# Final phase: new division of the output norm scaling among ScalarE, GpSimd and VectorE, with new completion semaphores

A Trainium2 kernel in raw Bass, reviewed for correctness before it was run.

## The reference

~~~python
import math
import jax, jax.numpy as jnp
from jax import lax
import numpy as np
D_MODEL = 1024
BATCH = 1
SEQ = 256
DEPTH = 1
DEC_BATCH = 1
DEC_SEQ = 512
PAST_LEN = 128
GRID_W = 64
NA_WIDTH = D_MODEL // 2
NA_HEAD_DIM = 64
NA_HEADS = NA_WIDTH // NA_HEAD_DIM
NA_KH = 8
NA_KW = 16
NA_QB = 16
NA_KB = 32
RWKV_WIDTH = D_MODEL - NA_WIDTH
RWKV_HEAD_DIM = 64
RWKV_HEADS = RWKV_WIDTH // RWKV_HEAD_DIM
DECAY_LORA = 64
ICLR_LORA = 64
GATE_LORA = 128
RWKV_SPLITS = (RWKV_WIDTH, RWKV_WIDTH, RWKV_WIDTH, DECAY_LORA, DECAY_LORA, ICLR_LORA, ICLR_LORA, GATE_LORA)
RWKV_IN = sum(RWKV_SPLITS)
IN_WIDTH = 3 * NA_WIDTH + RWKV_IN
N_GROUPS = 4
EXPERTS_PER_GROUP = 8
N_EXPERTS = N_GROUPS * EXPERTS_PER_GROUP
EXPERT_HIDDEN = 512
TOP_K_IN_GROUP = 2
MOE_BLOCK = 256
NORM_EPS = 1e-6
LNX_EPS = 64e-5
MASK_VALUE = -1e30
kernel_name = 'hybrid_na_rwkv7_hmoe_encoder'
def rms_norm(x, g):
    xf = x.astype(jnp.float32)
    y = xf * lax.rsqrt(jnp.mean(xf * xf, axis=-1, keepdims=True) + NORM_EPS)
    return (y * g.astype(jnp.float32)).astype(x.dtype)
def _na_column_tables():
    nqb = GRID_W // NA_QB
    qcols = np.arange(GRID_W).reshape(nqb, NA_QB)
    band_start = np.clip(np.arange(nqb) * NA_QB - NA_KW // 2, 0, GRID_W - NA_KB)
    colidx = band_start[:, None] + np.arange(NA_KB)[None, :]
    win_start = np.clip(qcols - NA_KW // 2, 0, GRID_W - NA_KW)
    kc = colidx[:, None, :]
    valid = (kc >= win_start[..., None]) & (kc < win_start[..., None] + NA_KW)
    dxidx = np.clip(kc - qcols[..., None] + NA_KW - 1, 0, 2 * NA_KW - 2)
    return colidx.astype(np.int32), valid, dxidx.astype(np.int32)
def neighbourhood_attention(q, k, v, rpb):
    bsz, seq, _ = q.shape
    rows = seq // GRID_W
    kh = min(NA_KH, rows)
    nqb = GRID_W // NA_QB
    colidx, valid, dxidx = _na_column_tables()
    shp = (bsz, rows, GRID_W, NA_HEADS, NA_HEAD_DIM)
    q, k, v = q.reshape(shp), k.reshape(shp), v.reshape(shp)
    rpb_t = jnp.transpose(rpb[:, :, dxidx], (0, 2, 3, 1, 4)).astype(jnp.float32)
    col_mask = jnp.asarray(np.where(valid, 0.0, MASK_VALUE), jnp.float32)[:, :, None, :]
    colidx_j = jnp.asarray(colidx)
    scale = NA_HEAD_DIM ** -0.5
    def row_step(args):
        i, q_row = args
        rs = jnp.clip(i - kh // 2, 0, rows - kh)
        k_r = lax.dynamic_slice_in_dim(k, rs, kh, axis=1)[:, :, colidx_j]
        v_r = lax.dynamic_slice_in_dim(v, rs, kh, axis=1)[:, :, colidx_j]
        dy = rs + jnp.arange(kh) - i + (NA_KH - 1)
        bias = rpb_t[:, :, :, dy, :]
        qb = q_row.reshape(bsz, nqb, NA_QB, NA_HEADS, NA_HEAD_DIM)
        s = jnp.einsum('bnqhd,bmnkhd->bhnqmk', qb, k_r).astype(jnp.float32) * scale + bias + col_mask
        p = jax.nn.softmax(s.reshape(bsz, NA_HEADS, nqb, NA_QB, kh * NA_KB), axis=-1).reshape(s.shape)
        o = jnp.einsum('bhnqmk,bmnkhd->bnqhd', p.astype(v.dtype), v_r)
        return o.reshape(bsz, GRID_W, NA_WIDTH)
    out = lax.map(row_step, (jnp.arange(rows), jnp.moveaxis(q, 1, 0)))
    return jnp.moveaxis(out, 0, 1).reshape(bsz, seq, NA_WIDTH)
def token_shift(z, mu):
    prev = jnp.pad(z[:, :-1], ((0, 0), (1, 0), (0, 0)))
    nxt = jnp.pad(z[:, 1:], ((0, 0), (0, 1), (0, 0)))
    return z + mu[0] * (prev - z) + mu[1] * (nxt - z)
def wkv7_scan(r, w, k, v, a, b, reverse):
    bsz, seq, nh, n = r.shape
    def step(S, inp):
        r_t, w_t, k_t, v_t, a_t, b_t = inp
        sa = jnp.einsum('bhvk,bhk->bhv', S, a_t)
        S = S * w_t[:, :, None, :] + sa[..., None] * b_t[:, :, None, :] + v_t[..., None] * k_t[:, :, None, :]
        return S, jnp.einsum('bhvk,bhk->bhv', S, r_t)
    S0 = jnp.zeros((bsz, nh, n, n), jnp.float32)
    xs = tuple(jnp.moveaxis(t, 1, 0) for t in (r, w, k, v, a, b))
    _, ys = lax.scan(step, S0, xs, reverse=reverse)
    return jnp.moveaxis(ys, 0, 1)
def rwkv7_direction(rh, k, vh, kk, xw, xa, w0, w2, a0, a2, k_a, r_k, reverse):
    bsz, seq, _ = k.shape
    heads = lambda t: t.reshape(bsz, seq, RWKV_HEADS, RWKV_HEAD_DIM)
    logw = -jax.nn.softplus(-(w0 + jnp.tanh(xw) @ w2)) - 0.5
    decay = jnp.exp(-jnp.exp(logw))
    a = jax.nn.sigmoid(a0 + xa @ a2)
    kdh = heads(k * (1.0 + (a - 1.0) * k_a))
    wkv = wkv7_scan(rh, heads(decay), kdh, vh, -kk, kk * heads(a), reverse)
    bonus = jnp.sum(rh * kdh * r_k, axis=-1, keepdims=True) * vh
    return wkv, bonus
def rwkv7_bidirectional(z, mu, w0, w2, a0, a2, g2, k_k, k_a, r_k, lnx_g, lnx_b):
    bsz, seq, _ = z.shape
    heads = lambda t: t.reshape(bsz, seq, RWKV_HEADS, RWKV_HEAD_DIM)
    z = token_shift(z.astype(jnp.float32), mu.astype(jnp.float32))
    cuts = [int(c) for c in np.cumsum(RWKV_SPLITS)[:-1]]
    r, k, v, xw_f, xw_b, xa_f, xa_b, xg = jnp.split(z, cuts, axis=-1)
    g = jax.nn.sigmoid(xg) @ g2.astype(jnp.float32)
    kk = heads(k * k_k)
    kk = kk / jnp.maximum(jnp.sqrt(jnp.sum(kk * kk, axis=-1, keepdims=True)), 1e-12)
    rh, vh = heads(r), heads(v)
    wkv_f, bonus_f = rwkv7_direction(rh, k, vh, kk, xw_f, xa_f, w0[0], w2[0], a0[0], a2[0], k_a, r_k, False)
    wkv_b, bonus_b = rwkv7_direction(rh, k, vh, kk, xw_b, xa_b, w0[1], w2[1], a0[1], a2[1], k_a, r_k, True)
    wkv = wkv_f + wkv_b
    mean = jnp.mean(wkv, axis=-1, keepdims=True)
    var = jnp.mean(jnp.square(wkv - mean), axis=-1, keepdims=True)
    y = ((wkv - mean) * lax.rsqrt(var + LNX_EPS)).reshape(bsz, seq, RWKV_WIDTH) * lnx_g + lnx_b
    y = y + (bonus_f + bonus_b).reshape(bsz, seq, RWKV_WIDTH)
    return y * g
def hmoe(h, rg_w, rg_b, re_w, re_b, w1, w3, w2):
    bsz, seq, d = h.shape
    hf = h.reshape(-1, d)
    n_tok = hf.shape[0]
    pg = jax.nn.softmax((hf @ rg_w + rg_b).astype(jnp.float32), axis=-1)
    gsel = jnp.argmax(pg, axis=-1)
    gw = jnp.max(pg, axis=-1, keepdims=True)
    le = (hf @ re_w + re_b).astype(jnp.float32).reshape(n_tok, N_GROUPS, EXPERTS_PER_GROUP)
    le = jnp.take_along_axis(le, gsel[:, None, None], axis=1)[:, 0]
    top_p, top_i = lax.top_k(jax.nn.softmax(le, axis=-1), TOP_K_IN_GROUP)
    top_p = top_p / jnp.sum(top_p, axis=-1, keepdims=True)
    eid = (gsel[:, None] * EXPERTS_PER_GROUP + top_i).reshape(-1)
    wts = (gw * top_p).reshape(-1)
    tok = jnp.repeat(jnp.arange(n_tok, dtype=jnp.int32), TOP_K_IN_GROUP)
    n_slot = eid.shape[0]
    order = jnp.argsort(eid)
    se = eid[order]
    counts = jnp.bincount(eid, length=N_EXPERTS)
    start = jnp.cumsum(counts) - counts
    pcounts = (counts + MOE_BLOCK - 1) // MOE_BLOCK * MOE_BLOCK
    pend = jnp.cumsum(pcounts)
    pstart = pend - pcounts
    pos = pstart[se] + jnp.arange(n_slot) - start[se]
    n_blocks = -(-n_slot // MOE_BLOCK) + N_EXPERTS
    buf_tok = jnp.zeros((n_blocks * MOE_BLOCK,), jnp.int32).at[pos].set(tok[order])
    buf_w = jnp.zeros((n_blocks * MOE_BLOCK,), jnp.float32).at[pos].set(wts[order])
    block_exp = jnp.minimum(jnp.searchsorted(pend, jnp.arange(n_blocks) * MOE_BLOCK, side='right'), N_EXPERTS - 1)
    def block_step(args):
        t, e, wt = args
        xb = hf[t]
        hid = jax.nn.silu(xb @ w1[e]) * (xb @ w3[e])
        return (hid @ w2[e]) * wt[:, None].astype(hf.dtype)
    yb = lax.map(block_step, (buf_tok.reshape(n_blocks, MOE_BLOCK), block_exp, buf_w.reshape(n_blocks, MOE_BLOCK)))
    out = jnp.zeros_like(hf).at[buf_tok].add(yb.reshape(-1, d))
    return out.reshape(bsz, seq, d)
def encoder_layer(x, c, ada_w, ada_b, norm1_g, norm2_g, w_in, na_rpb, rwkv_mu, rwkv_w0, rwkv_w2,
                  rwkv_a0, rwkv_a2, rwkv_g2, rwkv_kk, rwkv_ka, rwkv_rk, rwkv_lnx_g, rwkv_lnx_b, w_out,
                  router_g_w, router_g_b, router_e_w, router_e_b, exp_w1, exp_w3, exp_w2):
    mod = (jax.nn.silu(c) @ ada_w + ada_b)[:, None, :]
    sh1, sc1, g1, sh2, sc2, g2 = jnp.split(mod, 6, axis=-1)
    h = rms_norm(x, norm1_g) * (1 + sc1) + sh1
    z = h @ w_in
    q_a, k_a, v_a, z_r = jnp.split(z, [NA_WIDTH, 2 * NA_WIDTH, 3 * NA_WIDTH], axis=-1)
    att = neighbourhood_attention(q_a, k_a, v_a, na_rpb)
    rec = rwkv7_bidirectional(z_r, rwkv_mu, rwkv_w0, rwkv_w2, rwkv_a0, rwkv_a2, rwkv_g2,
                              rwkv_kk, rwkv_ka, rwkv_rk, rwkv_lnx_g, rwkv_lnx_b).astype(x.dtype)
    x = x + g1 * (jnp.concatenate([att, rec], axis=-1) @ w_out)
    h = rms_norm(x, norm2_g) * (1 + sc2) + sh2
    x = x + g2 * hmoe(h, router_g_w, router_g_b, router_e_w, router_e_b, exp_w1, exp_w3, exp_w2)
    return x
def setup_inputs(seed: int = 0) -> dict:
    key = jax.random.key(seed)
    ks = jax.random.split(key, 32)
    nrm = lambda i, shape, s: jax.random.normal(ks[i], shape, jnp.float32) * s
    L, D = DEPTH, D_MODEL
    return {
        'x_prompt': nrm(0, (BATCH, SEQ, D), 1.0),
        'x_sample': nrm(1, (DEC_BATCH, DEC_SEQ, D), 1.0),
        'c_prompt': nrm(2, (BATCH, D), 1.0),
        'c_sample': nrm(3, (DEC_BATCH, D), 1.0),
        'ada_w': nrm(4, (L, D, 6 * D), 0.5 * D ** -0.5),
        'ada_b': nrm(5, (L, 6 * D), 0.02),
        'norm1_g': 1.0 + nrm(6, (L, D), 0.05),
        'norm2_g': 1.0 + nrm(7, (L, D), 0.05),
        'w_in': nrm(8, (L, D, IN_WIDTH), D ** -0.5),
        'na_rpb': nrm(9, (L, NA_HEADS, 2 * NA_KH - 1, 2 * NA_KW - 1), 0.1),
        'rwkv_mu': jax.random.uniform(ks[10], (L, 2, RWKV_IN), jnp.float32, 0.0, 0.5),
        'rwkv_w0': jax.random.uniform(ks[11], (L, 2, RWKV_WIDTH), jnp.float32, -6.5, -1.5),
        'rwkv_w2': nrm(12, (L, 2, DECAY_LORA, RWKV_WIDTH), 0.1 * DECAY_LORA ** -0.5),
        'rwkv_a0': nrm(13, (L, 2, RWKV_WIDTH), 0.1),
        'rwkv_a2': nrm(14, (L, 2, ICLR_LORA, RWKV_WIDTH), 0.1 * ICLR_LORA ** -0.5),
        'rwkv_g2': nrm(15, (L, GATE_LORA, RWKV_WIDTH), GATE_LORA ** -0.5),
        'rwkv_kk': 0.85 + nrm(16, (L, RWKV_WIDTH), 0.05),
        'rwkv_ka': 1.0 + nrm(17, (L, RWKV_WIDTH), 0.05),
        'rwkv_rk': nrm(18, (L, RWKV_HEADS, RWKV_HEAD_DIM), 0.1),
        'rwkv_lnx_g': 1.0 + nrm(19, (L, RWKV_WIDTH), 0.05),
        'rwkv_lnx_b': nrm(20, (L, RWKV_WIDTH), 0.02),
        'w_out': nrm(21, (L, D, D), D ** -0.5),
        'router_g_w': nrm(22, (L, D, N_GROUPS), D ** -0.5),
        'router_g_b': nrm(23, (L, N_GROUPS), 0.01),
        'router_e_w': nrm(24, (L, D, N_EXPERTS), D ** -0.5),
        'router_e_b': nrm(25, (L, N_EXPERTS), 0.01),
        'exp_w1': nrm(26, (L, N_EXPERTS, D, EXPERT_HIDDEN), D ** -0.5),
        'exp_w3': nrm(27, (L, N_EXPERTS, D, EXPERT_HIDDEN), D ** -0.5),
        'exp_w2': nrm(28, (L, N_EXPERTS, EXPERT_HIDDEN, D), EXPERT_HIDDEN ** -0.5),
        'final_g': 1.0 + nrm(29, (D,), 0.05),
    }
def reference(x_prompt, x_sample, c_prompt, c_sample, ada_w, ada_b, norm1_g, norm2_g, w_in, na_rpb,
              rwkv_mu, rwkv_w0, rwkv_w2, rwkv_a0, rwkv_a2, rwkv_g2, rwkv_kk, rwkv_ka, rwkv_rk,
              rwkv_lnx_g, rwkv_lnx_b, w_out, router_g_w, router_g_b, router_e_w, router_e_b,
              exp_w1, exp_w3, exp_w2, final_g):
    def trunk(x, c):
        for l in range(DEPTH):
            x = encoder_layer(x, c, ada_w[l], ada_b[l], norm1_g[l], norm2_g[l], w_in[l], na_rpb[l],
                              rwkv_mu[l], rwkv_w0[l], rwkv_w2[l], rwkv_a0[l], rwkv_a2[l], rwkv_g2[l],
                              rwkv_kk[l], rwkv_ka[l], rwkv_rk[l], rwkv_lnx_g[l], rwkv_lnx_b[l], w_out[l],
                              router_g_w[l], router_g_b[l], router_e_w[l], router_e_b[l],
                              exp_w1[l], exp_w3[l], exp_w2[l])
        return rms_norm(x, final_g)
    y_prompt = trunk(x_prompt, c_prompt)
    y_sample = trunk(x_sample, c_sample)
    return (y_prompt, y_sample)
_drawn_inputs = setup_inputs
def setup_inputs(seed=0):
    import zlib
    import numpy as np
    out = dict(_drawn_inputs(seed))
    spreads = {}
    factors = {'norm1_g': 3.697,
     'norm2_g': 2.914,
     'na_rpb': 8.0,
     'rwkv_w2': 8.0,
     'rwkv_a0': 7.772,
     'rwkv_a2': 7.573,
     'rwkv_kk': 3.478,
     'rwkv_ka': 3.449,
     'rwkv_lnx_g': 6.252,
     'rwkv_lnx_b': 24.076,
     'router_g_b': 8.0,
     'router_e_b': 6.728}
    for name, (base, spread) in spreads.items():
        noise = np.random.default_rng([zlib.crc32(name.encode()), seed]).standard_normal(out[name].shape)
        drawn = base * np.exp(spread * noise) if base else spread * noise
        out[name] = __import__('jax').numpy.asarray(drawn.astype(out[name].dtype))
    for name, factor in factors.items():
        out[name] = (out[name] * factor).astype(out[name].dtype)
    return out
~~~

## The kernel before

This version passed the check below.

Parts that the change does not touch are left out, as marked.

~~~python
from contextlib import ExitStack
import numpy as np
import concourse.bass as bass
import concourse.mybir as mybir
f32 = mybir.dt.float32
f16 = mybir.dt.float16
i32 = mybir.dt.int32
u32 = mybir.dt.uint32
ALU = mybir.AluOpType
ACT = mybir.ActivationFunctionType
AX = mybir.AxisListType.X
P = 128
D = 1024
KD = D // P
T_S, T_P = 512, 256
NT_S, NT_P = T_S // P, T_P // P
NT = NT_S + NT_P
TOK = NT * P
W = 512
HD = 64
NH = W // HD
NPAIR = NH // 2
GW = 64
QB, KB = 16, 32
NQB = GW // QB
NZ = 15
ZLORA = 12
NE, EPG, NG = 32, 8, 4
HID = 512
KH = HID // P
BLK = 64
MAX_OVER = 2 * TOK // BLK
NBLK = NE + MAX_OVER
EPS = 1e-6
LNX_EPS = 64e-5
DECAY = float(np.exp(-0.5))
BIG = 3.0e38
U_SCALE = 2048.0
C = 64
# ... lines 40 to 50 left out
def constants():
# ... lines 52 to 70 left out
    c["c_eye"] = np.tile(np.eye(C, dtype=np.float32), (2, 1))
    c["c_eye16"] = np.tile(np.eye(C, dtype=np.float16), (2, 1))
# ... lines 73 to 80 left out
    c["c_eps"] = np.tile(np.array([EPS, LNX_EPS], np.float32), (P, 1))
# ... lines 82 to 84 left out
    for kind, n in enumerate((0, 1, 3)):
# ... lines 86 to 90 left out
        mask[kind] = np.tile(np.where(ok, 0.0, -1e30), (8, 1))
    c["c_window"] = np.ascontiguousarray(mask.transpose(1, 0, 2))
    e = np.arange(NE, dtype=np.float32)
    c["c_expert"] = np.tile(e, (P, 1))
    c["c_fall8"] = np.tile(8.0 - np.arange(8, dtype=np.float32), (P, 1))
    c["c_first"] = np.tile(e * BLK, (P, 1))
# ... lines 97 to 107 left out
def build(nc, A, O, upto=7):
    ctx = ExitStack()
    with ctx:
        sems = {}
        def sem(name):
            if name not in sems:
                sems[name] = nc.alloc_semaphore(name=name)
            return sems[name]
        def dram(name, shape, dt=f32):
            return nc.dram_tensor(name, shape, dt, kind="Internal").ap()
        ARENA = 53200
        arena = ctx.enter_context(nc.sbuf_tensor("arena", [P, ARENA], f32))
# ... lines 120 to 125 left out
        psum = ctx.enter_context(nc.psum_tensor("bank", [P, 8 * 512], f32))[:, :]
# ... lines 127 to 151 left out
        NWIN = 3
# ... lines 153 to 173 left out
        ZCOL = 3 * W
# ... lines 175 to 177 left out
        NCHUNK = 6 * D // 512
        ring = [("ada", c) for c in range(NCHUNK)] + [("wv", 0)]
        TMOD = len(order) - (NCHUNK - 4)
# ... lines 181 to 228 left out
        def pool_phase1(pool):
            nc.gpsimd.memset(siluT, 0.0).then_inc(sem("silu_zero"), 1)
        def act_phase1(act):
            own = Own(act, sem("act_own"))
# ... lines 233 to 253 left out
            for i, (kind, c, _) in enumerate(order):
# ... lines 255 to 265 left out
                else:
                    if i == 0:
                        act.wait_ge(sem("mu_ready"), 1)
                    dst = lz[:, c - ZLORA, :] if c >= ZLORA else zs[i % 2]
                    if c < ZLORA and i >= 5:
                        act.wait_ge(sem("z_tr"), i - 4)
                    nc.scalar.mul(dst[:, 0:T_S], b0, mu[:, c, 2:3]).then_inc(sem("proj_act"), 1)
                    nc.scalar.mul(dst[:, T_S:TOK], b1[:, 0:T_P], mu[:, c, 2:3]).then_inc(sem("proj_act"), 1)
                    if c < ZLORA and i >= 4:
                        act_z_evac(act, i - 1)
                if i == 15:
# ... lines 277 to 301 left out
        def dve_phase1(dve):
# ... lines 303 to 335 left out
            for i, (kind, c, _) in enumerate(order):
# ... lines 337 to 347 left out
                nc.vector.scalar_tensor_tensor(dst[:, T_S:TOK - 1], b1[:, 1:T_P], mu[:, c, 1:2], dst[:, T_S:TOK - 1], ALU.mult, ALU.add).then_inc(sem("z_ready"), 1)
                if c < ZLORA and i >= 4:
                    dve_z_evac(dve, i - 1)
        def pe_phase1(pe):
            def mod(i, r):
# ... lines 353 to 355 left out
                for k in range(2):
                    for q in range(4):
                        nc.tensor.matmul(bank[i % 2][32 * q:32 * q + 32, :], siluT[:, 2 * q + k, :], adaw[r % 2][:, 2 * q + k, :],
                                         start=(k == 0), stop=(k == 1 and q > 0), tile_position=(0, 32 * q))
                nc.tensor.matmul(bank[i % 2][0:32, :], sel[0:1, 2, 0:32], adab[r % 2][0:1, :],
                                 start=False, stop=True).then_inc(sem("mod_mm"), 1)
# ... lines 362 to 421 left out
        GR = [T_S // GW, T_P // GW]
        TOFF = [0, T_S]
# ... lines 424 to 469 left out
        def pool_phase2(pool):
            for d in range(2):
                other = slice(64 - d * 64, 128 - d * 64)
                nc.gpsimd.memset(w_lora[other, 2 * d:2 * d + 2, :], 0.0).then_inc(sem("lora_zero"), 1)
            pool.wait_ge(sem("lora_zero"), 2)
            own = Own(pool, sem("pool_own2"))
            for t in range(NT):
                nc.gpsimd.tensor_tensor(kkn[:, t, :], rkv[:, 1, t, :], kk_row, ALU.mult).then_inc(sem("kk_raw"), 1)
                pool.wait_ge(sem("kk_raw"), t + 1)
                if t:
                    pool.wait_ge(sem("kk_sum"), t)
                nc.gpsimd.tensor_tensor(sq2, kkn[:, t, :], kkn[:, t, :], ALU.mult).then_inc(sem("kk_sq"), 1)
                if t:
                    bonus_terms(pool, own, t - 1)
            bonus_terms(pool, own, NT - 1)
        def bonus_terms(pool, own, t):
            pool.wait_ge(sem("key_ready"), t + 1)
            if t:
                pool.wait_ge(sem("bonus_read"), t)
            nc.gpsimd.tensor_tensor(bon, sg[:, t % 2, 0, 2, :], sg[:, t % 2, 1, 2, :], ALU.add).then_inc(sem("keys_added"), 1)
            pool.wait_ge(sem("keys_added"), t + 1)
            own.link(nc.gpsimd.tensor_tensor(bon, bon, rkv[:, 0, t, :], ALU.mult))
            nc.gpsimd.tensor_tensor(bon, bon, rk_row, ALU.mult).then_inc(sem("bonus_ready"), 1)
        def act_phase2(act):
            nc.scalar.activation(lz[:, 0, :], lz[:, 0, :], ACT.Tanh).then_inc(sem("lz_act"), 1)
# ... lines 495 to 564 left out
        NSC = 6
        AT, AO = 4, 6
# ... lines 567 to 569 left out
        NI = len(items)
        nmax, psum_row, pinv = (take(NI) for _ in range(3))
        assert top[0] <= at_lz + 3 * TOK
        KIND = [0, 1, 1, 2]
# ... lines 574 to 580 left out
        def pool_phase3(pool):
            for i, (g, n, h) in enumerate(items):
                nq, nk = GR[g] * QB, GR[g] * KB
                pool.wait_ge(sem("p_inv"), i + 1)
                nc.gpsimd.tensor_scalar(sc[i % NSC][0:nq, 0:nk], sc[i % NSC][0:nq, 0:nk], pinv[0:nq, i:i + 1], None, ALU.mult).then_inc(sem("p_ready"), 1)
        def act_phase3(act):
            for i in range(NI + AO):
# ... lines 588 to 593 left out
                if AT <= i < NI + AT:
# ... lines 595 to 599 left out
                    nc.scalar.copy(pT[j % 2][:, 0:n_t], bank[3 + j % 2][:, 0:n_t]).then_inc(sem("pT_ready"), 1)
                if i >= AO and (i - AO) % 2 == 1:
                    j = i - AO
                    g, n, h = items[j]
# ... lines 604 to 624 left out
        def pe_phase3(pe):
            for i in range(NI + AO):
# ... lines 627 to 644 left out
                if i >= AO:
# ... lines 646 to 649 left out
                    pe.wait_ge(sem("pT_ready"), j + 1)
                    if h == 0 and (g, n) != (0, 0):
                        pe.wait_ge(sem(f"band_in{g}{n}"), 16 * GR[g])
                    if j >= 4 and h % 2 == 0:
                        pe.wait_ge(sem("o_ready"), j // 2 - 1)
                    for s in range(2 - g):
# ... lines 656 to 683 left out
        STEPS = len(steps)
        N0 = 2 * NT_S
        fresh = (0, N0)
        SQ, XP = 5, 5
# ... lines 688 to 708 left out
        def pool_phase4(pool):
            own = Own(pool, sem("pool_own4"))
            for i in range(2):
                nc.gpsimd.memset(stp[i].rearrange("p d j c -> p (d j c)"), 0.0).then_inc(sem("zero4"), 1)
            pool.wait_ge(sem("consts4_in"), 80)
            def rows(k):
# ... lines 715 to 717 left out
                if k >= 3:
                    pool.wait_ge(sem("st_mm"), k - 2)
                last = own.done(nc.gpsimd.tensor_tensor(tb[:, 0], kkn[:, t, :], sgw[k % 2][:, 1, :], ALU.mult))
                pool.wait_ge(sem("exps"), 3 * k + 2)
                own.wait(last)
                nc.gpsimd.tensor_tensor(tb[:, 0], tb[:, 0], cinv, ALU.mult).then_inc(sem("btok_ready"), 1)
                nc.gpsimd.tensor_tensor(tb[:, 1], sgw[k % 2][:, 2, :], cinv, ALU.mult).then_inc(sem("ktok_ready"), 1)
                if k:
                    pool.wait_ge(sem("tr_mm"), 4 * k)
                nc.gpsimd.tensor_tensor(tok_r, rkv[:, 0, t, :], cin, ALU.mult).then_inc(sem("rtok_ready"), 1)
            def first_x(k):
                pool.wait_ge(sem("nt_ready"), k + 1)
                if k:
                    pool.wait_ge(sem("x_mm"), XP * (k - 1) + 1)
                e16 = eye16.unsqueeze(1).to_broadcast([P, NH, C])
                nc.gpsimd.tensor_tensor(xs[0].rearrange("p g j c -> p (g j) c"), nm[0].rearrange("p g j r c -> p (g j) r c")[:, :, 0, :],
                                        e16, ALU.add).then_inc(sem("x0_ready"), 1)
                la = Lb[k % 3].rearrange("p e j c -> p (e j) c")[:, :, 0:C]
                nc.gpsimd.tensor_tensor(la, la, eye.unsqueeze(1).to_broadcast([P, NH, C]), ALU.subtract).then_inc(sem("less_eye"), 1)
            rows(0)
            first_x(0)
            for n in range(STEPS):
# ... lines 740 to 742 left out
                if n == N0 + 1:
                    pool.wait_ge(sem("y_mean"), 1)
                    centre(nc.gpsimd, y_of(0), nrm4[:, 0:NT_S * NH]).then_inc(sem("y_centred"), 1)
                    v4, bon = v_of(0)
                    own.done(nc.gpsimd.tensor_tensor(v4, v4, bon, ALU.mult))
                if n == N0 + 3:
                    pool.wait_ge(sem("y_rstd"), 1)
                    scale_shift(nc.gpsimd, own, 0)
            pool.wait_ge(sem("y_ready"), STEPS)
            v4, bon = v_of(1)
            nc.gpsimd.tensor_tensor(v4, v4, bon, ALU.mult).then_inc(sem("v_bonus"), 1)
            pool.wait_ge(sem("row5_ready"), 12)
            pool.wait_ge(sem("sel5_in"), 32)
            for g in range(2):
                nc.gpsimd.tensor_tensor(ss_row[:, g, 1, :], ss_row[:, g, 1, :], n2_row, ALU.mult)
        def tiles_of(g):
            return slice(0, NT_S) if g == 0 else slice(NT_S, NT)
# ... lines 760 to 777 left out
        def act_phase4(act):
# ... lines 779 to 792 left out
            def bk_out(k, q):
                act.wait_ge(sem("tr_mm"), 4 * k + q + 1)
                if k and q == 0:
                    act.wait_ge(sem("L_mm"), 2 * k)
                nc.scalar.copy(bkT[:, q], bank[q].rearrange("p (j c) -> p j c", j=NPAIR)).then_inc(sem("bkT_ready"), 1)
# ... lines 798 to 1013 left out
        def pe_phase4(pe):
# ... lines 1015 to 1057 left out
            def square(n, l):
                was = nm[0] if l == 1 else nm[1 + (l - 1) % 2]
                for g in range(2):
                    if l == 1 and g == 0:
                        pe.wait_ge(sem("m0_ready"), n + 1)
                        pe.wait_ge(sem("nm_act"), SQ * n)
                    if l == 1 and g == 1:
                        pe.wait_ge(sem("nm_dve"), (SQ - 1) * n)
                    if l > 1 and (g == 0 or l == SQ):
                        pe.wait_ge(sem("nm_act"), SQ * n + l - 1)
                    if l > 1 and (g == 1 or l == SQ):
                        pe.wait_ge(sem("nm_dve"), (SQ - 1) * n + l - 1)
                    for j in range(NPAIR):
                        for half in HALF2:
# ... lines 1072 to 1076 left out
                            else:
                                at = (g * NPAIR + j) * C
                                ins = mm(bank[5][half, at:at + C], nt, m, g == 0 and j == 0)
                    if l < SQ or g == 1:
                        ins.then_inc(sem("sq_mm"), 1)
# ... lines 1082 to 1104 left out
            def through(m, L, q, src, crossed=0):
                for turn in range(2):
                    if turn and crossed:
                        pe.wait_ge(sem("crossed_mm"), crossed)
                    for j in range(NPAIR):
# ... lines 1110 to 1138 left out
            def advance(m):
                t, f, _ = steps[m]
                pe.wait_ge(sem("u1_ready"), m + 1)
                for j in range(NPAIR):
                    for q, src in ((0, u1), (1, rkv[:, 2, t, :])):
                        for s, half in enumerate(HALF2):
                            for e, out in enumerate(HALF2):
                                ins = mm(bank[2 + (f ^ s)][out, j * C:(j + 1) * C], tok_bk[m % 3][half, q, hcol(2 * j + e)], src[half, hcol(2 * j + e)],
                                         j == 0 and q == 0)
                ins.then_inc(sem("st_mm"), 1)
            def outcome(m):
# ... lines 1150 to 1217 left out
        top[0] = base5
        x2 = take(NT * D).rearrange("p (t d) -> p t d", t=NT)
        g2_row = take(2 * D).rearrange("p (g d) -> p g d", g=2)
        wts = take(NT * 2).rearrange("p (t k) -> p t k", k=2)
        pos_i = take(NT * 2).bitcast(i32).rearrange("p (t k) -> p t k", k=2)
        base6 = top[0]
        NSLOT = 3
        WEXP = 2 * KD * HID + KH * D
# ... lines 1226 to 1270 left out
        def sp_phase5(sp):
# ... lines 1272 to 1278 left out
            for t in range(NT):
                sp.dma_start(x2[:, t, :], x_tile[t]).then_inc(sem("x5_in"), 16)
            unused = y_dram[NE * BLK:, :].rearrange("(p s) (j n) -> p (s j) n", p=P, n=512)
            sp.dma_start(unused, zero.unsqueeze(1).to_broadcast([P, MAX_OVER * BLK // P * 2, 512])).then_inc(sem("unused_zero"), 16)
# ... lines 1283 to 1300 left out
        def pool_phase5(pool):
            nc.gpsimd.memset(zero, 0.0).then_inc(sem("zero5"), 1)
            pool.wait_ge(sem("slots_zero"), 16)
            pool.wait_ge(sem("consts5_in"), 16 * 10)
            pool.wait_ge(sem("pos_ready"), 1)
            for t in range(NT):
                for k in range(2):
                    nc.gpsimd.indirect_dma_start(slot_dram, bass.IndirectOffsetOnAxis(ap=pos_i.bitcast(u32)[:, t, k:k + 1], axis=0),
                                                 token_i[:, t:t + 1], None).then_inc(sem("slot_out"), 16)
            pool.wait_ge(sem("slot_out"), 16 * 2 * NT)
        def act_phase5(act):
            own = Own(act, sem("act_own5"))
            for t in range(NT):
                act.wait_ge(sem("x2_ready"), t + 1)
                if t:
                    own.wait(own.n)
                own.link(nc.scalar.activation(sq5, x2[:, t, :], ACT.Square, scale=1.0 / 32.0, accum_out=stat5[:, t, 0:1]))
                own.done(nc.scalar.activation(stat5[:, t, 1:2], stat5[:, t, 0:1], ACT.Sqrt, bias=eps[:, 0:1]))
                if t:
# ... lines 1320 to 1331 left out
        MODS = [(2, g1_row, None), (3, ss_row, 0), (4, ss_row, 1), (5, g2_row, None)]
        def dve_phase5(dve):
# ... lines 1334 to 1336 left out
            def residual(t):
# ... lines 1338 to 1345 left out
                own.wait(k)
                nc.vector.tensor_tensor(x2[:, t, :], x2[:, t, :], tmp, ALU.add).then_inc(sem("x2_ready"), 1)
            def norm(t):
                dve.wait_ge(sem("act_own5"), 2 * t + 2)
                own.link(nc.vector.reciprocal(stat5[:, t, 2:3], stat5[:, t, 1:2]))
                own.link(nc.vector.scalar_tensor_tensor(h2[t % 2], x2[:, t, :], stat5[:, t, 2:3], ss_row[:, group(t), 1, :], ALU.mult, ALU.mult))
                nc.vector.tensor_tensor(h2[t % 2], h2[t % 2], ss_row[:, group(t), 0, :], ALU.add).then_inc(sem("h2_ready"), 1)
            def scores(t):
# ... lines 1354 to 1470 left out
        HALF = HID // 2
        idx_o = take(1).bitcast(i32)
        LOOP = 2 * NSLOT
        idx_c = [take(1).bitcast(i32) for _ in range(LOOP)]
        xg = [take(D) for _ in range(2)]
        xT = [take(KD * BLK).rearrange("p (k c) -> p k c", k=KD) for _ in range(2)]
        sil, hid = take(HALF), take(HALF)
        hidT = take(HALF).rearrange("p (c n t) -> p c n t", c=2, n=2)
        yb = [take(HID) for _ in range(2)]
        top6 = top[0]
        assert top6 <= ARENA - 2 * WEXP
        y_v = y_dram.rearrange("s (j n) -> s j n", j=2)
        CREDIT = 3
        class Main:
            over = ""
            credit = CREDIT
            def __init__(self, e, u, n, wn, sn, qn):
                self.q, self.qn = u % LOOP, qn
                self.e, self.n, self.w, self.wn, self.s, self.sn = e, n, u % NSLOT, wn, u % 2, sn
                self.first_slot = e * BLK
            def sem(self, name):
                return sem(name)
        class Over:
            over = "over_"
            credit = 0
            def __init__(self, m, e=None):
                self.e, self.n, self.w, self.wn, self.s, self.sn = e, m, 0, m, 0, m
                self.q, self.qn = 0, m
                self.first_slot = m * BLK + NE * BLK
            def sem(self, name):
                return sem("over_" + name)
        def turns(eng, body, ahead=0, pairs=False):
            whole = (NE - ahead) // LOOP
            def block(i, u):
                return Main(i * LOOP + u, u, i * LOOP + u, i * (LOOP // NSLOT) + u // NSLOT, i * (LOOP // 2) + u // 2, i + u // LOOP)
            with eng.Fori(0, whole) as i:
                for u in range(LOOP):
                    body(block(i, u), *([block(i, u + 1)] if pairs else []))
            for u in range(NE - whole * LOOP):
                last = whole * LOOP + u == NE - 1
                body(block(whole, u), *([None if last else block(whole, u + 1)] if pairs else []))
        def overflow(eng, body, with_expert=False):
            count = eng.value_load(over_dram[0:1, 1:2], min_val=0, max_val=MAX_OVER)
            with eng.If(count > 0):
                with eng.Fori(0, count) as m:
                    e = eng.value_load(over_dram[bass.ds(m, 1), 0:1], min_val=0, max_val=NE - 1) if with_expert else None
                    body(Over(m, e))
            with eng.Else():
                pass
        WEIGHTS = (("h1_mm", w1_s, w1_v), ("h3_mm", w3_s, w3_v), ("y_mm6", w2_s, w2_v))
        def sp_phase6(sp):
            for k in range(NSLOT):
                for name in ("h1_mm", "h3_mm") + (("y_mm6",) if k == 2 else ()):
                    sp.sem_inc(sem(f"{name}_w{k}"), 16)
            for k in range(LOOP):
                sp.dma_start(idx_c[k][0:BLK, :], slot_dram[k * BLK:(k + 1) * BLK, :]).then_inc(sem(f"idx_in{k}"), 16)
            for k in range(2):
                sp.dma_start(w2_s[k], w2_v[k]).then_inc(sem(f"y_mm6_w{k}"), 16)
            def ahead(c):
                static = isinstance(c.n, int)
                if not static or c.n + LOOP < NE:
                    sp.wait_ge(sem(f"xg_in{c.s}"), 16 * c.sn + 16)
                    sp.dma_start(idx_c[c.q][0:BLK, :], slot_dram[bass.ds(c.first_slot + LOOP * BLK, BLK), :]).then_inc(sem(f"idx_in{c.q}"), 16)
                if not static or c.n + NSLOT < NE:
                    for name, slot, view in WEIGHTS:
                        sp.wait_ge(sem(name), CREDIT + c.n + 1)
                        sp.dma_start(slot[c.w], one(view, c.e + NSLOT)).then_inc(sem(f"{name}_w{c.w}"), 16)
            turns(sp, ahead, ahead=NSLOT)
            def over(c):
                sp.wait_ge(sem("over_y_out0"), 32 * c.n + 16)
                sp.dma_start(idx_o[0:BLK, :], slot_dram[bass.ds(c.first_slot, BLK), :]).then_inc(c.sem("idx_in0"), 16)
                for name, slot, view in WEIGHTS:
                    sp.dma_start(slot[0], one(view, c.e)).then_inc(c.sem(f"{name}_w0"), 16)
            sp.wait_ge(sem("y_mm6"), CREDIT + NE)
            overflow(sp, over, with_expert=True)
        def pool_phase6(pool):
            def gather(c):
                pool.wait_ge(c.sem(f"idx_in{c.q}"), 16 * c.qn + 16)
                if not c.over:
                    pool.wait_ge(sem("xT_mm"), CREDIT + c.n - 1)
                pool.sem_inc(sem("pool_turn"), 1)
                idx = idx_o if c.over else idx_c[c.q]
                nc.gpsimd.indirect_dma_start(xg[c.s][0:BLK, :], None, h2_dram,
                                             bass.IndirectOffsetOnAxis(ap=idx.bitcast(u32)[0:BLK, :], axis=0)).then_inc(c.sem(f"xg_in{c.s}"), 16)
            turns(pool, gather)
            overflow(pool, gather)
        def act_phase6(act):
            for name in ("y_out0", "y_out1", "over_y_out0"):
                act.sem_inc(sem(name), 16)
            for name in ("xT_ready", "sil_ready", "hidT_ready"):
                act.sem_inc(sem(name), CREDIT)
            def rows(c):
                k = c.credit + c.n + 1
                act.wait_ge(c.sem("xT_mm"), k)
                if not c.over:
                    act.wait_ge(sem("h3_mm"), k - 2)
                nc.scalar.copy(xT[c.s], bank[0].rearrange("p (k c) -> p k c", k=KD)).then_inc(c.sem("xT_ready"), 1)
            def body(c, after=None):
                k = c.credit + c.n + 1
                act.wait_ge(c.sem("h1_mm"), k)
                if not c.over:
                    act.wait_ge(sem("hid_ready"), k - 1)
                nc.scalar.activation(sil, bank[1 + 2 * c.s][:, 0:HALF], ACT.Silu).then_inc(c.sem("sil_ready"), 1)
                if after:
                    rows(after)
                act.wait_ge(c.sem("hidT_mm"), k)
                if not c.over:
                    act.wait_ge(sem("y_mm6"), k - 1)
                nc.scalar.copy(hidT, bank[5][:, 0:HALF].rearrange("p (c n t) -> p c n t", c=2, n=2)).then_inc(c.sem("hidT_ready"), 1)
                act.wait_ge(c.sem("y_ready6"), k)
                for j in range(2):
                    act.dma_start(y_v[bass.ds(c.first_slot, BLK), j, :], yb[c.s][j * BLK:(j + 1) * BLK, :]).then_inc(c.sem(f"y_out{c.s}"), 16)
            rows(Main(0, 0, 0, 0, 0, 0))
            turns(act, body, ahead=1, pairs=True)
            act.wait_ge(sem("y_out0"), 16 + 32 * NE // 2)
            act.wait_ge(sem("y_out1"), 16 + 32 * NE // 2)
            def over(c):
                rows(c)
                body(c)
                act.wait_ge(sem("over_y_out0"), 32 * c.n + 48)
            overflow(act, over)
        def dve_phase6(dve):
            for name in ("hid_ready", "y_ready6"):
                dve.sem_inc(sem(name), CREDIT)
            def body(c):
                k = c.credit + c.n + 1
                dve.wait_ge(c.sem("sil_ready"), k)
                dve.wait_ge(c.sem("h3_mm"), k)
                if not c.over:
                    dve.wait_ge(sem("hidT_mm"), k - 1)
                nc.vector.tensor_tensor(hid, bank[2 + 2 * c.s][:, 0:HALF], sil, ALU.mult).then_inc(c.sem("hid_ready"), 1)
                dve.wait_ge(c.sem("y_mm6"), k)
                if not c.over:
                    dve.wait_ge(sem(f"y_out{c.s}"), 32 * c.sn + 16)
                nc.vector.tensor_copy(yb[c.s], bank[6 + c.s]).then_inc(c.sem("y_ready6"), 1)
            turns(dve, body)
            overflow(dve, body)
        def pe_phase6(pe):
            for name in ("xT_mm", "h1_mm", "h3_mm", "hidT_mm", "y_mm6"):
                pe.sem_inc(sem(name), CREDIT)
            def rows(c):
                k = c.credit + c.n + 1
                pe.wait_ge(c.sem(f"xg_in{c.s}"), 16 * c.sn + 16)
                if not c.over:
                    pe.wait_ge(sem("xT_ready"), k - 1)
                pe.sem_inc(sem("pe_turn"), 1)
                for j in range(KD):
                    ins = nc.tensor.transpose(bank[0][:, j * BLK:(j + 1) * BLK], xg[c.s][0:BLK, j * P:(j + 1) * P], ident[0:BLK, 0:BLK])
                ins.then_inc(c.sem("xT_mm"), 1)
            def body(c, after=None):
                k = c.credit + c.n + 1
                pe.wait_ge(c.sem("xT_ready"), k)
                for name, slot, b, free in (("h1_mm", w1_s, 1, "sil_ready"), ("h3_mm", w3_s, 2, "hid_ready")):
                    pe.wait_ge(c.sem(f"{name}_w{c.w}"), 16 * c.wn + 16)
                    if not c.over:
                        pe.wait_ge(sem(free), k - 2)
                    for j in range(KD):
                        for n in range(2):
                            ins = nc.tensor.matmul(bank[b + 2 * c.s][BLK * n:BLK * n + BLK, 0:HALF], xT[c.s][:, j, :],
                                                   slot[c.w][:, j, n * HALF:(n + 1) * HALF], start=(j == 0), stop=(j == KD - 1))
                    ins.then_inc(c.sem(name), 1)
                if after:
                    rows(after)
                pe.wait_ge(c.sem("hid_ready"), k)
                if not c.over:
                    pe.wait_ge(sem("hidT_ready"), k - 1)
                for j in range(2):
                    ins = nc.tensor.transpose(bank[5][:, j * P:(j + 1) * P], hid[:, j * P:(j + 1) * P], ident)
                ins.then_inc(c.sem("hidT_mm"), 1)
                pe.wait_ge(c.sem("hidT_ready"), k)
                pe.wait_ge(c.sem(f"y_mm6_w{c.w}"), 16 * c.wn + 16)
                if not c.over:
                    pe.wait_ge(sem("y_ready6"), k - 2)
                for j in range(KH):
                    for n in range(2):
                        ins = nc.tensor.matmul(bank[6 + c.s][BLK * n:BLK * n + BLK, :], hidT[:, j % 2, j // 2, :],
                                               w2_s[c.w][:, j, n * 512:(n + 1) * 512], start=(j == 0), stop=(j == KH - 1))
                ins.then_inc(c.sem("y_mm6"), 1)
            def over(c):
                rows(c)
                body(c)
            rows(Main(0, 0, 0, 0, 0, 0))
            turns(pe, body, ahead=1, pairs=True)
            overflow(pe, over)
        top[0] = base6
        f_row = take(D)
        sq7 = take(D)
        stat7 = take(NT * 4).rearrange("p (t m) -> p t m", t=NT)
        assert top[0] <= ARENA - 2 * WEXP
        top[0] = ARENA - 2 * WEXP
        ya = [[take(D) for _ in range(2)] for _ in range(NT)]
        yo = [take(D) for _ in range(NT)]
        y_out_v = [O[1][0, t * P:(t + 1) * P, :] for t in range(NT_S)] + [O[0][0, t * P:(t + 1) * P, :] for t in range(NT_P)]
        def sp_phase7(sp):
            sp.dma_start(f_row, A["final_row"].partition_broadcast(P)).then_inc(sem("final_in"), 16)
            for t in range(NT):
                sp.wait_ge(sem("final_odd" if t % 2 else "final_even"), t // 2 + 1)
                sp.dma_start(y_out_v[t], yo[t]).then_inc(sem("final_out"), 16)
            sp.wait_ge(sem("final_out"), 16 * NT)
        def pool_phase7(pool):
            for t in range(NT):
                for k in range(2):
                    nc.gpsimd.indirect_dma_start(ya[t][k], None, y_dram,
                                                 bass.IndirectOffsetOnAxis(ap=pos_i.bitcast(u32)[:, t, k:k + 1], axis=0)).then_inc(sem(f"rows_in{t}"), 16)
            pool.wait_ge(sem("final_in"), 16)
            for t in range(0, NT, 2):
                pool.wait_ge(sem("unit_ready"), t + 1)
                nc.gpsimd.tensor_tensor(yo[t], yo[t], f_row, ALU.mult).then_inc(sem("final_even"), 1)
        def act_phase7(act):
            own = Own(act, sem("act_own7"))
            def first_row(t):
                act.wait_ge(sem(f"rows_in{t}"), 32)
                nc.scalar.mul(ya[t][0], ya[t][0], wts[:, t, 0:1]).then_inc(sem("first_scaled"), 1)
            def unit(t):
                act.wait_ge(sem("root_inv"), t + 1)
                nc.scalar.mul(yo[t], x2[:, t, :], stat7[:, t, 2:3]).then_inc(sem("unit_ready"), 1)
            first_row(0)
            first_row(1)
            for t in range(NT):
                act.wait_ge(sem("joined"), t + 1)
                if t:
                    own.wait(own.n)
                own.link(nc.scalar.activation(sq7, x2[:, t, :], ACT.Square, scale=1.0 / 32.0, accum_out=stat7[:, t, 0:1]))
                own.done(nc.scalar.activation(stat7[:, t, 1:2], stat7[:, t, 0:1], ACT.Sqrt, bias=eps[:, 0:1]))
                if t + 2 < NT:
                    first_row(t + 2)
                if t:
                    unit(t - 1)
            unit(NT - 1)
        def dve_phase7(dve):
            own = Own(dve, sem("dve_own7"))
            dve.wait_ge(sem("final_in"), 16)
            def join(t):
                a, b = ya[t]
                dve.wait_ge(sem(f"rows_in{t}"), 32)
                dve.wait_ge(sem("first_scaled"), t + 1)
                own.link(nc.vector.scalar_tensor_tensor(a, b, wts[:, t, 1:2], a, ALU.mult, ALU.add))
                own.link(nc.vector.tensor_tensor(a, a, g2_row[:, group(t), :], ALU.mult))
                nc.vector.tensor_tensor(x2[:, t, :], x2[:, t, :], a, ALU.add).then_inc(sem("joined"), 1)
            def root(t):
                dve.wait_ge(sem("act_own7"), 2 * t + 2)
                nc.vector.reciprocal(stat7[:, t, 2:3], stat7[:, t, 1:2]).then_inc(sem("root_inv"), 1)
            def scaled(t):
                dve.wait_ge(sem("unit_ready"), t + 1)
                nc.vector.tensor_tensor(yo[t], yo[t], f_row, ALU.mult).then_inc(sem("final_odd"), 1)
            for t in range(NT):
                join(t)
                if t:
                    root(t - 1)
                if t >= 3 and t % 2:
                    scaled(t - 2)
            root(NT - 1)
            scaled(NT - 1)
        def run_phase(sp=None, pool=None, act=None, dve=None, pe=None):
            with nc.Block() as block:
                for engine, own_program in ((block.sync, sp), (block.gpsimd, pool), (block.scalar, act), (block.vector, dve), (block.tensor, pe)):
                    if own_program is not None:
                        engine(own_program)
            nc.clear_and_free_semaphores(list(sems.values()))
            sems.clear()
            nc.all_engine_barrier()
        for programs in ((sp_phase1, pool_phase1, act_phase1, dve_phase1, pe_phase1),
                         (sp_phase2, pool_phase2, act_phase2, dve_phase2, pe_phase2),
                         (sp_phase3, pool_phase3, act_phase3, dve_phase3, pe_phase3),
                         (sp_phase4, pool_phase4, act_phase4, dve_phase4, pe_phase4),
                         (sp_phase5, pool_phase5, act_phase5, dve_phase5, pe_phase5),
                         (sp_phase6, pool_phase6, act_phase6, dve_phase6, pe_phase6),
                         (sp_phase7, pool_phase7, act_phase7, dve_phase7, None))[:upto]:
            run_phase(*programs)
def layout(inputs):
    a = {k: np.ascontiguousarray(np.asarray(v)) for k, v in inputs.items()}
    a["c_cols"] = np.ascontiguousarray(np.stack([a.pop("c_sample")[0], a.pop("c_prompt")[0]], -1)
                                       .reshape(KD, P, 2).transpose(1, 0, 2))
    a["mu"] = np.ascontiguousarray(a.pop("rwkv_mu")[0].reshape(2, NZ, P).transpose(2, 1, 0))
    rpb = a.pop("na_rpb")[0]
    pad = np.pad(rpb, ((0, 0), (0, 0), (16, 16)))
    i, m = np.arange(8)[:, None, None, None], np.arange(8)[None, None, :, None]
    qc, kc = np.arange(QB)[None, :, None, None], np.arange(KB)[None, None, None, :]
    bias = np.stack([pad[:, m - i + 7, kc + off - qc + 15 + 16] for off in (0, -8, -16)])
    a["bias"] = np.ascontiguousarray(bias.reshape(3, NH, P, 8 * KB).transpose(0, 2, 1, 3))
    a["router_w"] = np.ascontiguousarray(np.concatenate([a.pop("router_g_w")[0], a.pop("router_e_w")[0]], 1)
                                         .reshape(KD, P, NG + NE).transpose(1, 0, 2))
    a["router_b"] = np.concatenate([a.pop("router_g_b")[0], a.pop("router_e_b")[0]])
    a["final_row"] = a.pop("final_g")
    a.update(constants())
    return a
def program(nc, inputs, upto=7):
    arrays = {f"in_{k}": v for k, v in layout(inputs).items()}
    A = {k[3:]: nc.dram_tensor(k, v.shape, mybir.dt.from_np(v.dtype), kind="ExternalInput").ap() for k, v in arrays.items()}
    O = [nc.dram_tensor("y_prompt", (1, T_P, D), f32, kind="ExternalOutput").ap(),
         nc.dram_tensor("y_sample", (1, T_S, D), f32, kind="ExternalOutput").ap()]
    build(nc, A, O, upto)
    return arrays
def kernel(**inputs):
    import concourse.bacc as bacc
    from concourse.bass_utils import run_bass_kernel_spmd
    nc = bacc.Bacc("TRN2", target_bir_lowering=False, num_devices=1)
    arrays = program(nc, inputs)
    r = run_bass_kernel_spmd(nc, [arrays], core_ids=[0])
    return r.results[0]["y_prompt"], r.results[0]["y_sample"]
~~~

## The change

The last phase joins the two expert rows of every token tile, adds the residual, applies the final RMS norm and stores the result. This version has GpSimd multiply the final gain row into the first five tiles, so VectorE no longer interleaves gain multiplies with its joins. For the last tile VectorE does the normalisation and the gain in one `scalar_tensor_tensor`, straight from `x2` and the reciprocal root. That removes a ScalarE pass and a cross-engine hop from the tail of the kernel.

~~~diff
--- before.py
+++ after.py
@@ -1663,20 +1663,20 @@
         y_out_v = [O[1][0, t * P:(t + 1) * P, :] for t in range(NT_S)] + [O[0][0, t * P:(t + 1) * P, :] for t in range(NT_P)]
         def sp_phase7(sp):
             sp.dma_start(f_row, A["final_row"].partition_broadcast(P)).then_inc(sem("final_in"), 16)
             for t in range(NT):
-                sp.wait_ge(sem("final_odd" if t % 2 else "final_even"), t // 2 + 1)
+                sp.wait_ge(sem("final_ready"), t + 1)
                 sp.dma_start(y_out_v[t], yo[t]).then_inc(sem("final_out"), 16)
             sp.wait_ge(sem("final_out"), 16 * NT)
         def pool_phase7(pool):
             for t in range(NT):
                 for k in range(2):
                     nc.gpsimd.indirect_dma_start(ya[t][k], None, y_dram,
                                                  bass.IndirectOffsetOnAxis(ap=pos_i.bitcast(u32)[:, t, k:k + 1], axis=0)).then_inc(sem(f"rows_in{t}"), 16)
             pool.wait_ge(sem("final_in"), 16)
-            for t in range(0, NT, 2):
+            for t in range(NT - 1):
                 pool.wait_ge(sem("unit_ready"), t + 1)
-                nc.gpsimd.tensor_tensor(yo[t], yo[t], f_row, ALU.mult).then_inc(sem("final_even"), 1)
+                nc.gpsimd.tensor_tensor(yo[t], yo[t], f_row, ALU.mult).then_inc(sem("final_ready"), 1)
         def act_phase7(act):
             own = Own(act, sem("act_own7"))
             def first_row(t):
                 act.wait_ge(sem(f"rows_in{t}"), 32)
@@ -1695,9 +1695,8 @@
                 if t + 2 < NT:
                     first_row(t + 2)
                 if t:
                     unit(t - 1)
-            unit(NT - 1)
         def dve_phase7(dve):
             own = Own(dve, sem("dve_own7"))
             dve.wait_ge(sem("final_in"), 16)
             def join(t):
@@ -1709,19 +1708,15 @@
                 nc.vector.tensor_tensor(x2[:, t, :], x2[:, t, :], a, ALU.add).then_inc(sem("joined"), 1)
             def root(t):
                 dve.wait_ge(sem("act_own7"), 2 * t + 2)
                 nc.vector.reciprocal(stat7[:, t, 2:3], stat7[:, t, 1:2]).then_inc(sem("root_inv"), 1)
-            def scaled(t):
-                dve.wait_ge(sem("unit_ready"), t + 1)
-                nc.vector.tensor_tensor(yo[t], yo[t], f_row, ALU.mult).then_inc(sem("final_odd"), 1)
             for t in range(NT):
                 join(t)
                 if t:
                     root(t - 1)
-                if t >= 3 and t % 2:
-                    scaled(t - 2)
             root(NT - 1)
-            scaled(NT - 1)
+            dve.wait_ge(sem("root_inv"), NT)
+            nc.vector.scalar_tensor_tensor(yo[NT - 1], x2[:, NT - 1, :], stat7[:, NT - 1, 2:3], f_row, ALU.mult, ALU.mult).then_inc(sem("last_ready"), 1)
         def run_phase(sp=None, pool=None, act=None, dve=None, pe=None):
             with nc.Block() as block:
                 for engine, own_program in ((block.sync, sp), (block.gpsimd, pool), (block.scalar, act), (block.vector, dve), (block.tensor, pe)):
                     if own_program is not None:
~~~

## The check

The check is the build for the chip, then a run in the instruction-level simulator with its race detector on. The run must end, and the outputs must be finite and agree with the reference within bounds. The ways it can end:

A. it passes
B. a data race: two accesses to the same memory (SBUF, PSUM or DRAM) that nothing orders, a PSUM bank conflict among them
C. a semaphore race: a wait that different increments can meet, or an increment or clear that is not ordered with a wait and can change what the wait sees
D. deadlock or hang: instructions wait on each other for ever, whether the build finds the cycle, the simulator stops, or the run times out
E. NaN or inf turns up in an output or on the way
F. wrong values: finite, but they differ from the reference by more than the check allows
G. a read of memory that was never written or still holds another tile's data, or an access out of bounds
H. the build refuses the kernel: no space, an operand or instruction that the hardware rules do not allow, or a check of the builder such as low-precision accumulation
I. the chip stops the program with an error

## The review, before the run

Only phase 7 changes. `NT = NT_S + NT_P` is 4 + 2 = 6, and `run_phase` clears every semaphore between phases, so all counts start at zero.

**Store side, semaphore `final_ready`.** This place deserves the least trust.
- SP loops `for t in range(NT)` and executes `sp.wait_ge(sem("final_ready"), t + 1)`. The thresholds are 1, 2, 3, 4, 5, 6.
- The only producer of `final_ready` is the GpSimd multiply inside `for t in range(NT - 1)`. It runs for t = 0..4 and adds one each time, so the final value is 5.
- The last tile is produced by VectorE, whose instruction ends in `.then_inc(sem("last_ready"), 1)`. That is another semaphore, and no engine waits on `last_ready` anywhere in phase 7.
- At t = 5 SP therefore needs 6 and the semaphore stays at 5. All of phase 7 is visible, PE has no program in it, and no credit is added with `sem_inc`.
- SP never issues the store of `yo[5]`, which is rows 128..255 of `y_prompt`. `final_out` stops at 80, short of the 96 in the closing wait, and SP never reaches the end of the block.

The missing wait on `last_ready` would otherwise suggest a race on `yo[5]`. It cannot occur, because the store sits behind the wait that is never met.

**`unit_ready`.** ScalarE runs `unit(t - 1)` for t = 1..5, giving five increments for tiles 0..4. GpSimd waits for 1..5. The counts match, and dropping `unit(NT - 1)` leaves no waiter without a producer.

**`root_inv`.** VectorE runs `root(0)` to `root(5)`, giving six increments. ScalarE waits for at most 5 and the new `dve.wait_ge(sem("root_inv"), NT)` waits for 6. All are met.

**Last-tile operands.**
- `stat7[:, 5, 2:3]` is written by the VectorE reciprocal and then read by VectorE as a per-partition scalar. The Trainium skill's VectorE page says such a same-engine read needs a semaphore, and the wait on `root_inv` supplies it.
- `x2[:, 5, :]` is written by `join(5)`, which signals `joined`. ScalarE waits for `joined` at 6 before its Square, and VectorE waits for `act_own7` at 12 in `root(5)`. The write is therefore ordered before the read.
- `f_row` is covered by VectorE's wait `final_in` >= 16 at the head of its program.

**`yo[0..4]`.** ScalarE writes, GpSimd multiplies in place after `unit_ready`, and SP stores after `final_ready`. One engine increments in tile order, so threshold t + 1 means tile t is done. Each tile has its own buffer, so none is reused.

**Gathers.** `ya[t][k]`, `rows_in{t}` at 32, `first_scaled` and `joined` are unchanged. GpSimd issues all 12 gathers before its first wait on `unit_ready`, so no cycle passes through the joins.

**Numerics and legality.** `(x2 * inv_root) * f_row` is the same product as before, in fp32, with a [P, 1] scalar and all operands in SBUF starting at partition 0. The same instruction form is used in `norm` in phase 5.

**First failure.** GpSimd, ScalarE and VectorE all finish their programs. SP alone remains on `final_ready` >= 6 with nothing left that can increment it. No earlier race, NaN or unwritten read was found in the changed lines.

Chances: A 1%, B 1%, C 2%, D 94%, E 0%, F 1%, G 0%, H 1%, I 0%.

Forecast: D.

## The result

The version deadlocked.

~~~text
DeadlockException: Deadlock detected!
simulate(): machine quiescent with 5 timeline(s) still parked — deadlock:
  core 0 I-13125: parked on SemWait { wait: SyncWait { sync_type: semaphore, id: 101, ant_name: Some("final_ready"), wait_mode: sem_ge_imm, wait_value: Some(6), wait_reg: None }, receive_overhead_ns: 0 }
  core 0 I-13293: parked on SemWait { wait: SyncWait { sync_type: semaphore, id: 97, ant_name: Some("barrier_Pool_Activation_PE_DVE_SP_release"), wait_mode: sem_ge_imm, wait_value: Some(1), wait_reg: None }, receive_overhead_ns: 4 }
  core 0 I-13295: parked on SemWait { wait: SyncWait { sync_type: semaphore, id: 97, ant_name: Some("barrier_Pool_Activation_PE_DVE_SP_release"), wait_mode: sem_ge_imm, wait_value: Some(1), wait_reg: None }, receive_overhead_ns: 12 }
  core 0 I-13297: parked on SemWait { wait: SyncWait { sync_type: semaphore, id: 97, ant_name: Some("barrier_Pool_Activation_PE_DVE_SP_release"), wait_mode: sem_ge_imm, wait_value: Some(1), wait_reg: None }, receive_overhead_ns: 11 }
  core 0 I-13301: parked on SemWait { wait: SyncWait { sync_type: semaphore, id: 96, ant_name: Some("barrier_Pool_Activation_PE_DVE_SP_gather"), wait_mode: sem_ge_imm, wait_value: Some(4), wait_reg: None }, receive_overhead_ns: 8 }
  The program has branches, so an instruction said to be still to come may never run.
  Core 0: SP is stuck at I-13125 (DMACopy, kernel.py:1668): final_ready (Sem101) is 5 and must be >= 6. Everything found on this core that adds to it has run; PL I-13175 (TensorTensor, kernel.py:1678) is the last in program order.
  Core 0: DVE is stuck at I-13297 (EventSemaphore, just after kernel.py:1718): barrier_Pool_Activation_PE_DVE_SP_release (Sem97) is 0 and must be >= 1. PL I-13302 (EventSemaphore, just before kernel.py:1724) would add 4, but comes 1 instruction after I-13301, where PL is stuck; 1 more instruction would add to it.
  Core 0: PL is stuck at I-13301 (EventSemaphore, just before kernel.py:1724): barrier_Pool_Activation_PE_DVE_SP_gather (Sem96) is 3 and must be >= 4. SP I-13298 (Drain, just after kernel.py:1668) would add 1, but comes 2 instructions after I-13125, where SP is stuck; 4 more instructions would add to it.
  Core 0: ACT is stuck at I-13293 (EventSemaphore, just after kernel.py:1686): barrier_Pool_Activation_PE_DVE_SP_release (Sem97) is 0 and must be >= 1. PL I-13302 (EventSemaphore, just before kernel.py:1724) would add 4, but comes 1 instruction after I-13301, where PL is stuck; 1 more instruction would add to it.
  ... the rest is left out
~~~

## The repair

A later version passed the same check. Against the failing version:

~~~diff
--- before.py
+++ after.py
@@ -1658,19 +1658,22 @@
         stat7 = take(NT * 4).rearrange("p (t m) -> p t m", t=NT)
         assert top[0] <= ARENA - 2 * WEXP
         top[0] = ARENA - 2 * WEXP
         ya = [[take(D) for _ in range(2)] for _ in range(NT)]
         yo = [take(D) for _ in range(NT)]
         y_out_v = [O[1][0, t * P:(t + 1) * P, :] for t in range(NT_S)] + [O[0][0, t * P:(t + 1) * P, :] for t in range(NT_P)]
         def sp_phase7(sp):
             sp.dma_start(f_row, A["final_row"].partition_broadcast(P)).then_inc(sem("final_in"), 16)
             for t in range(NT):
-                sp.wait_ge(sem("final_ready"), t + 1)
+                if t == NT - 1:
+                    sp.wait_ge(sem("last_ready"), 1)
+                else:
+                    sp.wait_ge(sem("final_ready"), t + 1)
                 sp.dma_start(y_out_v[t], yo[t]).then_inc(sem("final_out"), 16)
             sp.wait_ge(sem("final_out"), 16 * NT)
         def pool_phase7(pool):
             for t in range(NT):
                 for k in range(2):
                     nc.gpsimd.indirect_dma_start(ya[t][k], None, y_dram,
                                                  bass.IndirectOffsetOnAxis(ap=pos_i.bitcast(u32)[:, t, k:k + 1], axis=0)).then_inc(sem(f"rows_in{t}"), 16)
             pool.wait_ge(sem("final_in"), 16)
             for t in range(NT - 1):
~~~

## Why

**The fault.** The change put the producers of the finished tiles on two new semaphores but made the consumer wait on just one of them.

- In `sp_phase7`, SP executes `sp.wait_ge(sem("final_ready"), t + 1)` for t = 0..5, since `NT` is 6. The thresholds are 1 to 6.
- In `pool_phase7`, under `for t in range(NT - 1):`, GpSimd multiplies tiles 0 to 4 and ends each multiply in `.then_inc(sem("final_ready"), 1)`. That makes five increments.
- At the end of `dve_phase7`, VectorE writes `yo[NT - 1]` and ends in `.then_inc(sem("last_ready"), 1)`. Nothing in the failing phase waits on `last_ready`.

**Order of events.** SP's wait and store come first in code order. GpSimd's increments follow, and then VectorE's last instruction. The barrier comes at the end of the block in `run_phase`.

GpSimd's five increments release the stores of tiles 0 to 4. At t = 5 SP needs 6, and the tool reports `final_ready (Sem101) is 5 and must be >= 6`. The parked instruction is the store on line 1668, which carries the wait of line 1667. The tool adds `Everything found on this core that adds to it has run` and names the line 1678 multiply as the last in program order. No later instruction can supply the sixth increment.

The other parked timelines are consequences. GpSimd waits at the block's end because the gather count `is 3 and must be >= 4`. The missing 1 would come from SP's `Drain`, which stands behind the stuck store. ScalarE and VectorE have finished their programs and wait for the release that GpSimd would give. So SP waits on an increment that no instruction makes, and the other engines wait on SP. There is no cycle among the data waits.

**The repair.** These lines remove the fault:

- `if t == NT - 1:` with `sp.wait_ge(sem("last_ready"), 1)` makes the last store wait for the instruction that writes `yo[5]`.
- The `else` branch keeps `final_ready` at t + 1 for t = 0..4. Its thresholds are 1 to 5, against five increments.

This is a cure. SP now waits on the actual writer of each tile, so the last store is ordered after its data. Merely dropping the unmet wait would have left that store unordered with VectorE's write (not run). The repair changes no other line, so the GpSimd loop, the removal of `unit(NT - 1)` and the fused VectorE instruction all stand as they were.

Having VectorE increment `final_ready` instead would bring the count to 6. A threshold of 5 could then be reached by four GpSimd increments and VectorE's one, with tile 4 still unfinished (not run). Separate semaphores avoid that.

**Not settled.** Three of the five parked timelines show the release wait. The tool names I-13297 as VectorE, just after line 1718, and I-13293 as ScalarE, just after line 1686. I-13295 is not named in the printed text, and PE is the likely owner by elimination. No run shows whether the new division of work is faster.

## On a chip

The same wait would hang a chip: the increment does not exist in the program, so SP would never issue the last store and the execute would time out. This rests on the code and on the Trainium skill's page Debugging Trainium Hangs, which lists an unsatisfiable semaphore wait as a cause of kernel hangs; no chip run is shown.

## The review in hindsight

The review was right about the cause and the letter. The deciding step was to write out the thresholds of SP's loop, 1 to 6, beside the trips of `for t in range(NT - 1)`, 0 to 4, and then to look for a waiter on the newly introduced `last_ready`. The tool's 5 against 6 is that same count. It also saw why the absent wait on `last_ready` could not show up as a race first: the unordered store sits behind the wait that is never met.

The statement that SP alone remains on `final_ready` >= 6 also holds: one of the five parked timelines waits there, and it is SP's. The other four stop at the barrier that ends the block, which the review did not spell out.

## What to carry to other kernels

When work on one item of a loop moves to another engine, list for every semaphore touched the increments over all trips and the highest threshold any engine waits for; the total must reach it. Search every new semaphore name for a waiter: one that is incremented and never waited on often means a consumer still waits on the old name. When most engines are parked at a barrier, start from the one that is not; its wait is where to look for the cause, and check whether the barrier waits follow from it.
